# A change to a kernel

A Trainium2 kernel in raw Bass for eight cores. Each change is traced through the code before it is run; then its result is given, and at the end why.

## The inputs

From the reference program:

~~~python
D_MODEL = 1024
BATCH = 4
SEQ = 8192
DEPTH = 1
Q_BLOCK = 128
EPS = 1e-6
FOX_WIDTH = D_MODEL // 2
FOX_HEAD_DIM = 64
FOX_HEADS = FOX_WIDTH // FOX_HEAD_DIM
S5_WIDTH = D_MODEL // 2
S5_GROUP = 16
S5_GROUPS = S5_WIDTH // S5_GROUP
S5_STATE = 64
DT_MIN = 1e-3
DT_MAX = 1e-1
PROJ_SIZES = (FOX_WIDTH, FOX_WIDTH, FOX_WIDTH, FOX_HEADS, FOX_WIDTH,
              S5_WIDTH, S5_WIDTH,
              D_MODEL, D_MODEL)
PROJ_WIDTH = sum(PROJ_SIZES)
def setup_inputs(seed: int = 0) -> dict:
    key = jax.random.key(seed)
    ks = jax.random.split(key, 24)
    D, L, G, P, Cg = D_MODEL, DEPTH, S5_GROUPS, S5_STATE, S5_GROUP
    f32 = jnp.float32
    def nrm(k, shape, fan_in, s=1.0):
        return s * jax.random.normal(k, shape, f32) * fan_in ** -0.5
    x = jax.random.normal(ks[0], (BATCH, SEQ, D), f32)
    c = jax.random.normal(ks[1], (BATCH, D), f32)
    w_ada = nrm(ks[2], (L, D, 3 * D), D, 0.3)
    b_ada = 0.02 * jax.random.normal(ks[3], (L, 3 * D), f32)
    g_norm = 1.0 + 0.05 * jax.random.normal(ks[4], (L, D), f32)
    w_in = nrm(ks[5], (L, D, PROJ_WIDTH), D)
    b_f = 3.0 + 0.5 * jax.random.normal(ks[6], (L, FOX_HEADS), f32)
    n_idx = jnp.arange(P, dtype=f32)
    a_re = -0.5 + 0.01 * jax.random.normal(ks[7], (L, G, P), f32)
    a_im = jnp.broadcast_to(math.pi * n_idx, (L, G, P)) + 0.01 * jax.random.normal(ks[8], (L, G, P), f32)
    log_dt = jax.random.uniform(ks[9], (L, G), f32, math.log(DT_MIN), math.log(DT_MAX))
    b_re = nrm(ks[10], (L, G, P, Cg), 2 * Cg)
    b_im = nrm(ks[11], (L, G, P, Cg), 2 * Cg)
    c_re = nrm(ks[12], (L, G, Cg, P), 2 * P)
    c_im = nrm(ks[13], (L, G, Cg, P), 2 * P)
    d_skip = jax.random.normal(ks[14], (L, S5_WIDTH), f32)
    w_glu = nrm(ks[15], (L, S5_WIDTH, S5_WIDTH), S5_WIDTH)
    b_glu = 0.02 * jax.random.normal(ks[16], (L, S5_WIDTH), f32)
    w_up_a = nrm(ks[17], (L, FOX_WIDTH, D), FOX_WIDTH)
    w_up_b = nrm(ks[18], (L, S5_WIDTH, D), S5_WIDTH)
    w_out = nrm(ks[19], (L, D, D), D)
    g_final = 1.0 + 0.05 * jax.random.normal(ks[20], (D,), f32)
    return {"x": x, "c": c, "w_ada": w_ada, "b_ada": b_ada, "g_norm": g_norm,
            "w_in": w_in, "b_f": b_f, "a_re": a_re, "a_im": a_im, "log_dt": log_dt,
            "b_re": b_re, "b_im": b_im, "c_re": c_re, "c_im": c_im, "d_skip": d_skip,
            "w_glu": w_glu, "b_glu": b_glu, "w_up_a": w_up_a, "w_up_b": w_up_b,
            "w_out": w_out, "g_final": g_final}
~~~

## The kernel

This version passes the check below. Parts that the changes do not touch are left out, as marked.

~~~python
import math
import numpy as np
import ml_dtypes
from contextlib import ExitStack
import concourse.bass as bass
import concourse.mybir as mybir
from concourse.bass_utils import run_bass_kernel_spmd
F32 = mybir.dt.float32
BF16 = mybir.dt.bfloat16
I32 = mybir.dt.int32
AF = mybir.ActivationFunctionType
ALU = mybir.AluOpType
# ... lines 13 to 15 left out
NB = 8
NR = NB // 2
T = NB * 1024
PI = math.pi
C_Q, C_K, C_V, C_F, C_ZA, C_U, C_ZB, C_GA, C_GB = 0, 512, 1024, 1536, 1544, 2056, 2568, 3080, 4104
# ... lines 21 to 27 left out
class Steps:
    def __init__(self, K, eng, sem, name):
        self.eng = eng
        self.sem = sem
        self.n = 0
        self.at = Unknown() if K.counts is None else K.counts[name]
        self.named = K.named.setdefault(name, {})
    def done(self, ins, *names):
        ins.then_inc(self.sem, 1)
        self.n += 1
        for name in names:
            if name is not None:
                self.named[name] = self.n
    def note(self, name):
        self.named[name] = self.n
# ... lines 43 to 47 left out
def program(counts):
    nc = bass.Bass("TRN2", target_bir_lowering=False)
    K = Ctx()
    K.nc = nc
    K.counts = counts
    K.named = {}
    def din(name, shape, dt=F32):
        return nc.dram_tensor(name, list(shape), dt, kind="ExternalInput").ap()
    def dscr(name, shape, dt):
        return nc.dram_tensor(name, list(shape), dt, kind="Internal").ap()
    K.x = din("x", [T, D])
    K.cT = din("cT", [128, 8])
    K.w_ada = din("w_ada", [D, 3 * D])
    K.bada_col = din("bada_col", [128, 24])
    K.bgate_rep = din("bgate_rep", [128, D])
    K.gn_col = din("gn_col", [128, 8])
    K.w_in = din("w_in", [D, PW])
    K.bf_rep = din("bf_rep", [128, 64])
    K.w_glu = din("w_glu", [512, 512])
    K.bglu_col = din("bglu_col", [128, 4])
    K.w_up_a = din("w_up_a", [512, D])
    K.w_up_b = din("w_up_b", [512, D])
    K.w_out = din("w_out", [D, D])
    K.gfin_rep = din("gfin_rep", [128, D])
    K.s5_lam = din("s5_lam", [32, 2, 2, 64])
    K.s5_ldt = din("s5_ldt", [128, 32])
    K.s5_b = din("s5_b", [128, 32, 16])
    K.s5_c = din("s5_c", [512, 2, 2, 64])
    K.s5_d = din("s5_d", [128, 32])
    K.s5_bs = din("s5_bs", [128, 32, 16])
    K.s5_zrep = din("s5_zrep", [128, 3, 2048])
    K.ident_b = din("ident_b", [128, 128], BF16)
    K.ident_f = din("ident_f", [128, 128])
    K.tri_f = din("tri_f", [128, 128])
    K.msk_in = din("msk", [128, 2, 128], BF16)
    K.tri5_in = din("tri5", [128, 2, 128], BF16)
    K.tmask = din("tmask", [128, 128])
    K.nvec = din("nvec", [128, 4])
    K.ecol_in = din("ecol", [128, 320], BF16)
    K.erow_in = din("erowsel", [40, 1024], BF16)
    K.wj_in = din("wj", [128, 2])
    K.out = nc.dram_tensor("out", [T // 2, D], F32, kind="ExternalOutput").ap()
# ... lines 90 to 96 stand in the diff
    K.wb_upa = dscr("wb_upa", [128, 4, D], BF16)
    K.wb_upb = dscr("wb_upb", [128, 4, D], BF16)
    K.wb_out = dscr("wb_out", [128, 8, D], BF16)
    K.tab_c = dscr("tab_c", [2, 128, 2048], BF16)
    K.tab_s = dscr("tab_s", [2, 128, 4096], BF16)
    K.tab_e = dscr("tab_e", [2, 4096], F32)
    with ExitStack() as es:
        K.bar = es.enter_context(nc.semaphore("stage_done"))
        K.n_bar = 0
        def sb(name, shape, dt):
            return es.enter_context(nc.sbuf_tensor(name, list(shape), dt))
        K.cst = sb("cst", [128, 8], F32)
        K.id_b = sb("id_b", [128, 128], BF16)
        K.id_f = sb("id_f", [128, 128], F32)
        K.tri_fs = sb("tri_fs", [128, 128], F32)
        K.ones_f = sb("ones_f", [128, 128], F32)
        K.modc = sb("modc", [128, 24], F32)
        K.acol = sb("acol", [128, 8], F32)
        K.gate_bc = sb("gate_bc", [128, D], F32)
        K.G = sb("G", [128, NB * 8, 8], F32)
        K.Gend = sb("Gend", [128, NR, 8], F32)
        K.Gcar = sb("Gcar", [128, 8], F32)
        K.wj = sb("wj_s", [128, 2], F32)
        with ExitStack() as es5:
# ... lines 121 to 126 stand in the diff
        gate_stage(K)
# ... lines 128 to 139 left out
def front(K):
    nc = K.nc
    with ExitStack() as st:
        def sb(name, shape, dt):
            return st.enter_context(nc.sbuf_tensor(name, list(shape), dt))
        def ps(name, shape, dt):
            return st.enter_context(nc.psum_tensor(name, list(shape), dt))
        def sem(name):
            return st.enter_context(nc.semaphore(name))
        B = Ctx()
        B.xt = [sb(f"f_x{i}", [128, 4, D], F32) for i in range(3)]
        B.hn = [sb(f"f_hn{i}", [128, 4, D], BF16) for i in range(2)]
        B.hT = [sb(f"f_hT{i}", [128, 8, 512], BF16) for i in range(2)]
        B.junk = sb("f_junk", [128, D], BF16)
        B.ss = [sb(f"f_ss{i}", [128, 4], F32) for i in range(2)]
        B.rstd = [sb(f"f_rstd{i}", [128, 4], F32) for i in range(2)]
        B.wf = sb("f_wf", [128, 8, 8], BF16)
        B.bf_s = sb("f_bf", [128, 64], F32)
        B.lg = [sb(f"f_lg{i}", [128, 4, 8], F32) for i in range(4)]
        B.pfs = [sb(f"f_pfs{i}", [128, 2, 2, 8, 8], F32) for i in range(2)]
        B.pre = sb("f_pre", [128, 9, 8], F32)
        B.base = [sb(f"f_base{i}", [128, 8, 8], F32) for i in range(2)]
        B.cT16 = sb("f_cT16", [8, 1024], BF16)
        B.gcol = sb("f_gcol", [8, 1], F32)
        B.cT_s = sb("cT_s", [128, 8], F32)
        B.bada_s = sb("bada_s", [128, 24], F32)
        B.gn_s = sb("gn_s", [128, 8], F32)
        B.row = [sb(f"f_row{i}", [1, 256], F32) for i in range(2)]
        B.early = sb("f_early", [128, 2, 2048], F32)
        B.wa = [B.early[:, i, :].rearrange("p (k n) -> p k n", k=8) for i in range(2)]
        B.lam_in = sb("s5_lam_in", [32, 256], F32)
        B.ar = sb("s5_ar", [128, 32], F32)
        B.ai = sb("s5_ai", [128, 32], F32)
        B.dt_ = sb("s5_dt", [128, 32], F32)
        B.zr = sb("s5_zr", [128, 32], F32)
        B.zi = sb("s5_zi", [128, 32], F32)
        B.sm = [sb(f"s5_sm{i}", [128, 32], F32) for i in range(8)]
        (B.ZR, B.ZI, B.MAG, B.w1, B.w2, B.w3) = [sb("s5_" + nm, [128, 17, 32], F32) for nm in ("ZR", "ZI", "MAG", "w1", "w2", "w3")]
        B.SN = B.EI = B.w1
        B.CS = B.ER = B.w3
        B.ALR, B.ALI = B.w2, B.MAG
        B.CA16, B.CB16 = B.ZR, B.ZI
        B.sgn = sb("s5_sgn", [128, 1], F32)
        B.BB = sb("s5_BB", [128, 2, 32, 16], F32)
        B.Bn, B.Bs = B.BB[:, 0], B.BB[:, 1]
        B.dd = B.BB[:].rearrange("p a g c -> p (a g c)").rearrange("p (g n) -> p g n", g=8)
        pmq = [B.early[:, i, :].bitcast(BF16).rearrange("p (g n) -> p g n", g=32) for i in range(2)]
        B.Pm, B.Pp = pmq
        B.Qm = B.Pp
        B.c_in = sb("s5_cin", [128, 4, 256], F32)
        B.CrT = sb("s5_CrT", [128, 32, 16], F32)
        B.CiT = sb("s5_CiT", [128, 32, 16], F32)
        B.fr, B.fi, B.fa, B.ft = [sb("s5_" + nm, [128, 32], F32) for nm in ("fr", "fi", "fa", "ft")]
        B.ALRp, B.ALIp = B.w1[:, 0:8, :], B.w3[:, 0:8, :]
        B.uu = [sb(f"s5_u{i}", [128, 544], F32) for i in range(2)]
        B.u1, B.u2 = [u[:, 0:512].rearrange("p (g c) -> p g c", g=32) for u in B.uu]
        B.scr = B.uu[0][:].rearrange("p (i g) -> p i g", i=17)
        B.Dcol = sb("s5_Dcol", [128, 32], F32)
        B.tmask = sb("s5_tmask", [128, 128], F32)
        B.tt = B.c_in[:].rearrange("p s n -> p (s n)").rearrange("p (g n) -> p g n", g=8)
        B.zin = sb("s5c_zin", [128, 2, SW], F32)
        B.nv = sb("s5c_nv", [128, 4], F32)
# ... lines 202 to 401 left out
def front_scalar(K, B):
    a, pe, act, dve, pool = K.nc.scalar, B.pe, B.act, B.dve, B.pool
    th, sh, am1r = B.sm[0], B.sm[1], B.sm[2]
# ... lines 405 to 536 left out
def front_args_vector(K, B):
    v, pe, act, dve = K.nc.vector, B.pe, B.act, B.dve
    th, sh, am1r, am1i, rl2, kr, ki, tq = B.sm
# ... lines 540 to 573 left out
def front_powers_vector(K, B):
    v, act, dve = K.nc.vector, B.act, B.dve
    th, sh, am1r, am1i, rl2, kr, ki, tq = B.sm
# ... lines 577 to 706 left out
def front_slab_pool(K, B, s):
# ... lines 708 to 726 left out
    for k, (mg, sign) in enumerate(((B.inv, 1), (B.mag, 0))):
# ... lines 728 to 736 left out
        p.dma_start(out=K.tab_c[k, :, cs], in_=B.tA[:].rearrange("p g q -> p (g q)")).then_inc(B.tab_out, 16)
        p.dma_start(out=K.tab_s[k, :, 2 * s * SW:2 * (s + 1) * SW], in_=B.tB[:].rearrange("p g r q -> p (g r q)")).then_inc(B.tab_out, 16)
P2_AHEAD = 2
P2_DEFER = 6
P2_SLOTS = 5
P2_UNIT = [("q", 0), ("q", 1), ("k", 0), ("k", 1), ("v", 0), ("v", 1), ("k", 2), ("k", 3), ("v", 2), ("v", 3)]
# ... lines 743 to 748 stand in the diff
        for hl in range(2):
# ... lines 750 to 796 left out
def phase2(K):
    nc = K.nc
    with ExitStack() as st:
        def sb(name, shape, dt):
            return st.enter_context(nc.sbuf_tensor(name, list(shape), dt))
        def ps(name, shape, dt):
            return st.enter_context(nc.psum_tensor(name, list(shape), dt))
        def sem(name):
# ... lines 805 to 816 stand in the diff
        B.biasq = sb("p2_biasq", [128, 160, 8], F32)
        B.pT = [sb(f"p2_pT{i}", [128, 1024], BF16) for i in range(4)]
# ... lines 819 to 825 stand in the diff
        B.o4 = B.o[:].rearrange("p (b c) -> p b c", b=2)[:, :, 0:260].rearrange("p b (q c) -> p b q c", c=65)
        B.ring = []
        B.bank = {}
        B.mask_in = sem("p2_mask_in")
        B.w_in = [sem(f"p2_w_in{i}") for i in range(2)]
        B.h_in = [sem(f"p2_h_in{i}") for i in range(2)]
        B.c_in = [sem(f"p2_c_in{i}") for i in range(P2_SLOTS)]
        B.wo_in = sem("p2_wo_in")
# ... lines 834 to 840 stand in the diff
# ... lines 841 to 851 left out
def p2_load_hT(K, B, u):
# ... lines 853 to 856 left out
    for b in range(2):
        if u:
            s.wait_ge(B.pe.sem, B.pe.at["block", u - 1, b])
        s.dma_start(out=B.hT[b][:], in_=K.hT_d[2 * r + b]).then_inc(B.h_in[b], 16)
# ... lines 861 to 865 left out
# ... lines 866 to 872 stand in the diff
# ... lines 873 to 880 left out
    for hp in range(4):
        for p in range(NR):
# ... lines 883 to 893 left out
            if k < 8:
# ... lines 895 to 897 left out
                s.dma_start(out=B.wo32[:], in_=K.w_out[:, k * 128:(k + 1) * 128].rearrange("(kc p) n -> p kc n", p=128)).then_inc(B.wo_in, 16)
# ... lines 899 to 901 left out
            if p == 3 and 1 <= hp + 1 < 3:
                if hp == 0:
                    s.wait_ge(B.qkv_cast, 48)
                s.wait_ge(pe.sem, pe.at["block", (hp + 1) * NR - 1, 1])
# ... lines 906 to 910 left out
            if hp == 2 and p == 0:
                s.wait_ge(B.w_done, 1)
                s.dma_start(out=K.wu[:], in_=K.wb_in[:, :, C_U:C_U + 512]).then_inc(B.wu_in, 16)
            if hp == 3:
# ... lines 915 to 935 stand in the diff
def p2_take(K, B, key):
    t, act, dve = K.nc.tensor, B.act, B.dve
    k = len(B.ring)
    if k >= 2:
        old = B.ring[k - 2]
        t.wait_ge(dve.sem, dve.at["read", old])
        if old[0] == "p" and old[1] < NR:
            t.wait_ge(act.sem, act.at["read", old])
# ... lines 944 to 946 left out
def p2_piece(K, B, u, n):
# ... lines 948 to 951 left out
    key = ("p", u, tile)
    w = B.w[hp % 2]["qkv".index(what)]
    h = B.hT[b]
    if n == 0:
        t.wait_ge(B.w_in[hp % 2], 48 * (hp // 2 + 1))
# ... lines 957 to 973 left out
def p2_u_piece(K, B, n):
# ... lines 975 to 977 left out
    key = ("u", k, j)
# ... lines 979 to 989 left out
def p2_tensor(K, B):
# ... lines 991 to 999 left out
    for hp in range(4):
        for i in range(P2_N):
# ... lines 1002 to 1005 left out
            first, last = kt == 16 * sq, i == P2_LAST[sq, hl]
# ... lines 1007 to 1055 left out
def p2_scalar(K, B):
    a, pe, act, dve = K.nc.scalar, B.pe, B.act, B.dve
    for u in range(NR):
        for tile, (what, half) in enumerate(P2_UNIT):
            key = ("p", u, tile)
# ... lines 1061 to 1078 left out
def p2_evict(K, B, u, tile, whole):
    v, pe, dve = K.nc.vector, B.pe, B.dve
    what, half = P2_UNIT[tile]
    key = ("p", u, tile)
    p_t, slot = B.pb[B.bank[key]], u % P2_SLOTS
    v.wait_ge(pe.sem, pe.at[key])
    if not whole:
        v.wait_ge(B.act.sem, B.act.at["read", key])
# ... lines 1087 to 1093 left out
    else:
# ... lines 1095 to 1098 left out
        dve.done(v.tensor_scalar(out=dst[1][64:128, cs], in0=p_t[64:128, :], scalar1=by, scalar2=None, op0=ALU.mult), ("read", key))
def p2_u_evict(K, B, tile):
# ... lines 1101 to 1112 stand in the diff
        dve.done(v.memset(B.K[slot][0][64:128, :], 0.0))
    elif part == 1:
# ... lines 1115 to 1119 left out
def p2_y_evict(K, B, due):
# ... lines 1121 to 1124 left out
    if k >= 2:
        v.wait_ge(B.y_out[k % 2], 16 * (k // 2))
# ... lines 1127 to 1169 left out
def p2_pool(K, B):
# ... lines 1171 to 1180 left out
    for c0 in range(C_ZA, PW, 512):
        p.dma_start(out=K.wb_in[:, :, c0:c0 + 512], in_=K.w_in[:, c0:c0 + 512].rearrange("(kc p) n -> p kc n", p=128)).then_inc(B.w_cast, 16)
        n += 16
    for dst, src in ((K.wb_glu, K.w_glu), (K.wb_upa, K.w_up_a), (K.wb_upb, K.w_up_b)):
        p.dma_start(out=dst, in_=src.rearrange("(kc p) n -> p kc n", p=128)).then_inc(B.w_cast, 16)
# ... lines 1186 to 1188 left out
def s5_block(r, who):
    return 2 * r + (who == "A")
def s5_order():
    def sums(r):
        steps = []
        for who in "BA":
# ... lines 1195 to 1199 left out
            for sl in range(8):
                steps.append(("sum", r, who, sl))
                if sl >= 2:
                    steps.append(("p8", r, who, sl - 2))
# ... lines 1204 to 1210 stand in the diff
        pre = sum(step[0:3] in (("u", r + 1, "B"), ("ut", r + 1, "B")) for step in b)
        order += a[:1] + b[:4]
# ... lines 1213 to 1215 left out
        for i, step in enumerate(b[pre:]):
            while n < len(a) and (n - 9) * len(b[pre:]) <= i * len(a[9:]):
                order.append(a[n])
# ... lines 1219 to 1226 stand in the diff
        def sb(name, shape, dt):
            return st.enter_context(nc.sbuf_tensor(name, list(shape), dt))
        def ps(name, shape, dt):
            return st.enter_context(nc.psum_tensor(name, list(shape), dt))
        def sem(name):
# ... lines 1232 to 1239 stand in the diff
        B.Xp = sb("v_Xp", [128, 4096], BF16)
        B.yg = B.Xp
        B.XpT = sb("v_XpT", [128, 32, 128], BF16)
# ... lines 1243 to 1255 left out
        B.ring = {"f": [], "b": []}
# ... lines 1257 to 1264 stand in the diff
        B.dve = Steps(K, nc.vector, sem("v_dve"), "v_dve")
# ... lines 1266 to 1268 left out
        s5_scalar(K, B)
# ... lines 1270 to 1306 stand in the diff
    if k >= n:
        old = ring[k - n]
        steps = B.dve if old[0] in ("sum", "z") else B.act
        t.wait_ge(steps.sem, steps.at[("read",) + old])
    ring.append(step)
    B.bank[step] = banks[k % n]
    return banks[k % n]
def s5_tensor(K, B):
    t, pe, act, dve = K.nc.tensor, B.pe, B.act, B.dve
    for step in S5_ORDER:
# ... lines 1317 to 1335 stand in the diff
                ins = t.transpose(out=p[:, gg * 128:(gg + 1) * 128], in_=B.Ut[k % 2][:, i * 8 + gg, :], identity=K.id_b[:])
            pe.done(ins, step)
        elif kind == "sum":
            t.wait_ge(act.sem, act.at["read", "ut", r, who, i // 2])
            p = s5_take(K, B, "f", step)
            u_t, b_t = (B.UT[2], K.BA5p) if who == "B" else (B.UT[r % 2], K.BA5)
# ... lines 1342 to 1345 left out
        elif kind == "p8":
# ... lines 1347 to 1349 left out
            if r and who == "B" and i == 0:
                t.wait_ge(dve.sem, dve.at["carry", r - 1])
# ... lines 1352 to 1367 left out
        elif kind == "y":
            t.wait_ge(act.sem, act.at["read", "xp", r, "", i // 2])
# ... lines 1370 to 1383 stand in the diff
    x2 = B.gel[2 * (m % 3) + 1]
    a.wait_ge(dve.sem, dve.at["x3", r, m])
    act.done(a.activation(out=x2[:], in_=x2[:], func=AF.Tanh, scale=GC * 0.044715), ("tanh", r, m))
def s5_scalar(K, B):
    a, pe, act, dve = K.nc.scalar, B.pe, B.act, B.dve
    for step in S5_ORDER:
# ... lines 1390 to 1396 left out
        elif kind == "ut":
# ... lines 1398 to 1402 left out
            u_t = B.UT[2] if who == "B" else B.UT[r % 2]
# ... lines 1404 to 1409 left out
        elif kind == "y":
            xs = B.gel[2 * (i % 3)]
            a.wait_ge(pe.sem, pe.at[step])
            if i >= 3:
                a.wait_ge(dve.sem, dve.at["yg", r, i - 3])
            elif r:
                a.wait_ge(dve.sem, dve.at["yg", r - 1, 7])
# ... lines 1417 to 1422 stand in the diff
            if i == 0 and r:
# ... lines 1424 to 1433 left out
def s5_scaled(B, step):
    kind, r, who, i = step
    return (B.Xp if kind == "z" else B.SA if who == "A" else B.SP)[:, i * 512:(i + 1) * 512]
def s5_scale_vector(K, B, step, n):
# ... lines 1438 to 1445 stand in the diff
        v.wait_ge(pool.sem, pool.at["added", n - 2])
    s5_times(B, v, t1[:], t2[:], B.bank[step][:], s5_cos(tb[:, 0:256]), tb[:, 256:768], ("read",) + step)
    dve.note(("tab", n))
    dve.note(("products", n))
def s5_free_wait(K, B, e, step):
    kind, r, who, i = step
    if r and i == 0:
        e.wait_ge(B.pe.sem, B.pe.at[("yt", r - 1, "", 3) if kind == "z" else ("z", r - 1, "z", 7)])
def s5_carry_vector(K, B, r):
# ... lines 1455 to 1460 left out
    v.wait_ge(pe.sem, pe.at["p8", r, "A", 7])
# ... lines 1462 to 1478 left out
def s5_x3(K, B, r, m):
    v, dve = K.nc.vector, B.dve
    xs, x2 = B.gel[2 * (m % 3)], B.gel[2 * (m % 3) + 1]
    v.wait_ge(B.pool.sem, B.pool.at["x2", r, m])
    dve.done(v.scalar_tensor_tensor(out=x2[:], in0=x2[:], scalar=1.0 / 0.044715, in1=xs[:], op0=ALU.add, op1=ALU.mult), ("x3", r, m))
def s5_yg(K, B, r, m):
# ... lines 1485 to 1494 stand in the diff
    dve.done(v.memset(B.Xin8[:], 0.0))
    n = 0
    for step in S5_ORDER:
# ... lines 1498 to 1514 left out
def s5_pool(K, B):
    p, act, dve, pool = K.nc.gpsimd, B.act, B.dve, B.pool
    n = 0
    for step in S5_ORDER:
        kind, r, who, i = step
        if kind == "y":
            xs, x2 = B.gel[2 * (i % 3)], B.gel[2 * (i % 3) + 1]
            p.wait_ge(act.sem, act.at[("read",) + step])
# ... lines 1523 to 1529 left out
def gate_order():
    def gates(h):
        tiles = [("za", h, fc) for fc in range(4)]
        for fc in range(4):
            tiles += [("glu", h, fc), ("zb", h, fc)]
        return tiles
    order = gates(0)
# ... lines 1537 to 1543 stand in the diff
            order += gates(h + 1)
        order += [("o", h, e) for e in range(8)]
# ... lines 1546 to 1548 left out
def gate_stage(K):
    nc = K.nc
    with ExitStack() as st:
        def sb(name, shape, dt):
            return st.enter_context(nc.sbuf_tensor(name, list(shape), dt))
        def sem(name):
            return st.enter_context(nc.semaphore(name))
# ... lines 1556 to 1562 stand in the diff
        B.wgl = sb("g_wgl", [128, 4, 512], BF16)
# ... lines 1564 to 1569 left out
        B.merged = sb("g_merged", [128, 8, 512], BF16)
# ... lines 1571 to 1577 stand in the diff
        B.junk = sb("g_junk", [128, D], BF16)
# ... lines 1579 to 1586 left out
        B.gfin_in = sem("g_gfin_in")
# ... lines 1588 to 1596 stand in the diff
        B.x_in = [sem(f"g_x_in{i}") for i in range(4)]
# ... lines 1598 to 1608 left out
def gate_load_hT(K, B, h):
    s, (r, half) = K.nc.sync, divmod(h, 2)
    if h >= 2:
        s.wait_ge(B.pe.sem, B.pe.at["gb", h - 2, 7])
    s.dma_start(out=B.hT[h % 2][:], in_=K.hT_d[2 * r, :, :, half * 512:(half + 1) * 512]).then_inc(B.h_in[h % 2], 16)
def gate_load_y(K, B, h):
    s, (r, half) = K.nc.sync, divmod(h, 2)
# ... lines 1616 to 1623 stand in the diff
    s.dma_start(out=B.wza[:], in_=K.wb_in[:, :, C_ZA:C_ZA + 512]).then_inc(B.za_in, 16)
    gate_load_hT(K, B, 0)
    gate_load_y(K, B, 0)
    s.dma_start(out=B.wgl[:], in_=K.wb_glu).then_inc(B.gl_in, 16)
# ... lines 1628 to 1635 stand in the diff
    gate_load_hT(K, B, 1)
# ... lines 1637 to 1655 left out
def gate_take(K, B, tile):
# ... lines 1657 to 1663 stand in the diff
    return B.bank[tile]
def gate_tensor(K, B):
    t, pe, act, dve, pool = K.nc.tensor, B.pe, B.act, B.dve, B.pool
    for tile in GATE_ORDER:
        kind, h, i = tile
        h_t = B.hT[h % 2]
        if kind == "za" and i == 0:
            t.wait_ge(B.h_in[h % 2], 16 * (h // 2 + 1))
            if h == 0:
                t.wait_ge(B.za_in, 16)
        if kind == "glu" and i == 0:
            t.wait_ge(B.yb_in[h % 2], 16 * (h // 2 + 1))
# ... lines 1676 to 1683 stand in the diff
                t.wait_ge(dve.sem, dve.at["ready"])
                t.wait_ge(B.up_in, 32)
        if kind == "o" and i == 0:
            t.wait_ge(pool.sem, pool.at["merged", h, 7])
            if h == 0:
# ... lines 1689 to 1696 stand in the diff
            w, y = {"glu": (B.wgl, B.ybT), "ua": (B.wua, B.yag), "ub": (B.wub, B.ybg)}[kind]
            for kc in range(4):
# ... lines 1699 to 1704 left out
def gate_scalar(K, B):
    a, pe, act, dve = K.nc.scalar, B.pe, B.act, B.dve
# ... lines 1707 to 1716 stand in the diff
                a.wait_ge(dve.sem, dve.at["read", reader, h - 1, n - 2 + i])
# ... lines 1718 to 1723 left out
        elif kind == "o" and i % 2:
            jj, ss = i // 2, B.ss[h % 2]
            a.wait_ge(dve.sem, dve.at["read", "o", h, i])
# ... lines 1727 to 1733 left out
def gate_vector(K, B):
    v, pe, act, dve, pool = K.nc.vector, B.pe, B.act, B.dve, B.pool
    v.wait_ge(B.bgl_in, 16)
# ... lines 1737 to 1743 stand in the diff
            t1 = B.t[i % 2]
            if i == 0:
                v.wait_ge(B.ya_in[h % 2], 16 * (h // 2 + 1))
                if h >= 2:
                    v.wait_ge(pe.sem, pe.at["ua", h - 2, 7])
            v.wait_ge(act.sem, act.at[("read",) + tile])
# ... lines 1750 to 1753 left out
        elif kind == "zb":
            t1, t2 = B.t[2 * (i % 2)], B.t[2 * (i % 2) + 1]
            if i == 0 and h >= 2:
                v.wait_ge(pe.sem, pe.at["ub", h - 2, 7])
            v.wait_ge(B.yb_in[h % 2], 16 * (h // 2 + 1))
            v.wait_ge(act.sem, act.at[("read",) + tile])
# ... lines 1760 to 1764 left out
        elif kind in ("ua", "ub"):
            q = "ab".index(kind[1])
            if i >= 2:
# ... lines 1768 to 1776 stand in the diff
            fs = slice(fh * 512, (fh + 1) * 512)
# ... lines 1778 to 1790 left out
def gate_pool(K, B):
    p, pe, dve, pool = K.nc.gpsimd, B.pe, B.dve, B.pool
    for h in range(2 * NR):
        for fc in range(8):
            if fc == 0 and h:
                p.wait_ge(pe.sem, pe.at["o", h - 1, 7])
            p.wait_ge(dve.sem, dve.at["read", "ub", h, fc])
# ... lines 1798 to 1865 left out
def kernel(**inputs):
    NB = 8
# ... lines 1868 to 1876 left out
~~~

## The check

Each version is built for the chip and then run in the instruction-level simulator with its race detector on. The run must end, and the outputs must be finite and agree with the reference within bounds. A version can fail by a data race, a semaphore race, a deadlock, NaN or inf, wrong values, a read of memory that it has not written, or a refusal by the build. The simulator fills memory that was never written with NaN and refuses most reads of bytes that still belong to an earlier tile.

## Change 1, to the kernel above

~~~diff
--- before.py
+++ after.py
@@ -90,7 +90,8 @@
     K.hT_d = dscr("hT_d", [NB, 128, 8, 1024], BF16)
     K.yaT_d = dscr("yaT_d", [NR, 128, 4, 1024], BF16)
     K.ybT_d = dscr("ybT_d", [NR, 128, 4, 1024], BF16)
-    K.U_d = dscr("U_d", [U_AHEAD, 128, 32, 128], BF16)
+    K.U_d = dscr("U_d", [2, 128, 32, 128], BF16)
+    K.thga_d = dscr("thga_d", [2 * NR, 128, 8, 512], BF16)
     K.c_d = dscr("c_d", [NR, 8, 1024], BF16)
     K.wb_in = dscr("wb_in", [128, 8, PW], BF16)
     K.wb_glu = dscr("wb_glu", [128, 4, 512], BF16)
@@ -121,6 +122,9 @@
             K.T5, K.BA5, K.BA5p, K.CA5 = [es5.enter_context(nc.sbuf_tensor(name, [128, 32, 128], BF16)) for name in ("T5", "BA5", "BA5p", "CA5")]
             front(K)
             K.hT2 = [es5.enter_context(nc.sbuf_tensor(f"hT2_{i}", [128, 8, 1024], BF16)) for i in range(2)]
+            K.yo = [es5.enter_context(nc.sbuf_tensor(f"yo{i}", [128, 1024], BF16)) for i in range(2)]
+            K.y_out = [es5.enter_context(nc.semaphore(f"y_out{i}")) for i in range(2)]
+            K.U2 = [es5.enter_context(nc.sbuf_tensor(f"U2_{i}", [128, 32, 128], BF16)) for i in range(2)]
             K.wu = es5.enter_context(nc.sbuf_tensor("wu", [128, 8, 512], BF16))
             phase2(K)
             s5_stage(K)
@@ -743,6 +747,7 @@
 P2_PIECES = 8 * len(P2_UNIT)
 U_AHEAD = 4
 U_FROM = 50
+U_SEQ = [2, 3, 0, 1]
 def p2_tiles():
     tiles = []
     for sq in range(NR - 1, -1, -1):
@@ -805,12 +810,13 @@
             return st.enter_context(nc.semaphore(name))
         B = Ctx()
         B.Q = [[sb(f"Q{h}_{i}", [128, 1024], BF16) for h in "AB"] for i in range(P2_SLOTS)]
-        B.K2 = [sb(f"K_{i}", [128, 2, 2048], BF16) for i in range(P2_SLOTS)]
-        B.K = [[k[:, h, :] for h in range(2)] for k in B.K2]
-        B.Ut = B.K2[4 * NR % P2_SLOTS][:].rearrange("p h (g q) -> p (h g) q", q=128)
+        free = 4 * NR % P2_SLOTS
+        B.K = [[K.U2[1][:, 16 * h:16 * h + 16, :].rearrange("p g q -> p (g q)") for h in range(2)] if i == free else [sb(f"K{h}_{i}", [128, 2048], BF16) for h in "AB"] for i in range(P2_SLOTS)]
         B.V = [sb(f"V_{i}", [128, 16, 2, 65], BF16) for i in range(P2_SLOTS)]
         B.hT = K.hT2
-        B.w = [[sb(f"p2_{nm}{i}", [128, 8, 128], BF16) for nm in ("wq", "wk", "wv")] for i in range(2)]
+        w4 = K.U2[0][:].rearrange("p (w k) n -> p w k n", w=4)
+        w2 = [sb(f"p2_wv{i}", [128, 8, 128], BF16) for i in range(2)]
+        B.w = [[w4[:, 2 * i], w4[:, 2 * i + 1], w2[i][:]] for i in range(2)]
         B.msk = sb("p2_msk", [128, 2, 128], BF16)
         B.wo32 = sb("p2_wo32", [128, 8, 128], F32)
         B.wo16 = sb("p2_wo16", [128, 8, 128], BF16)
@@ -819,7 +825,7 @@
         B.rden = [sb(f"p2_rden{i}", [128, 2, 4], F32) for i in range(2)]
         B.zero = sb("p2_zero", [1, 260], BF16)
         B.y = [sb(f"p2_y{i}", [128, 2, 4, 128], BF16) for i in range(2)]
-        B.yo = [sb(f"p2_yo{i}", [128, 1024], BF16) for i in range(2)]
+        B.yo = K.yo
         B.s = [ps(f"p2_s{i}", [128, 1024], F32) for i in range(2)]
         B.o = ps("p2_o", [128, 1024], F32)
         B.pb = [ps(f"p2_b{i}", [128, 512], F32) for i in range(2)]
@@ -834,7 +840,7 @@
         B.wo_out = sem("p2_wo_out")
         B.w_cast = sem("p2_w_cast")
         B.qkv_cast = sem("p2_qkv_cast")
-        B.y_out = [sem(f"p2_y_out{i}") for i in range(2)]
+        B.y_out = K.y_out
         B.next_in = [sem(f"p2_next_in{i}") for i in range(2)]
         B.wu_in = sem("p2_wu_in")
         B.u_out = sem("p2_u_out")
@@ -866,7 +872,7 @@
 def p2_load_w(K, B, hp):
     s = K.nc.sync
     for w, c in zip(B.w[hp % 2], (C_Q, C_K, C_V)):
-        s.dma_start(out=w[:], in_=K.wb_in[:, :, c + hp * 128:c + (hp + 1) * 128]).then_inc(B.w_in[hp % 2], 16)
+        s.dma_start(out=w, in_=K.wb_in[:, :, c + hp * 128:c + (hp + 1) * 128]).then_inc(B.w_in[hp % 2], 16)
 def p2_sync(K, B):
     s, pe, dve, pool = K.nc.sync, B.pe, B.dve, B.pool
     p2_load_w(K, B, 0)
@@ -915,21 +921,19 @@
                 p2_u_sync(K, B, p)
             s.wait_ge(dve.sem, dve.at["y", hp, sq])
             s.dma_start(out=K.yaT_d[sq, :, hp, :], in_=B.yo[k % 2][:]).then_inc(B.y_out[k % 2], 16)
-    for q in range(2):
-        s.wait_ge(B.y_out[q], 16 * 2 * NR)
     s.wait_ge(B.wo_out, 128)
     for b in range(2):
         s.wait_ge(B.next_in[b], 16 * 3)
-    s.wait_ge(B.u_out, 16 * U_AHEAD)
+    s.wait_ge(B.u_out, 32)
 def p2_u_sync(K, B, p):
     s, pe, dve = K.nc.sync, B.pe, B.dve
-    for k in range(U_AHEAD + 2):
-        if p == (0 if k < 2 else p2_u_span(k - 2)):
-            s.wait_ge(pe.sem, pe.at["block", 4 * NR - 1, k] if k < 2 else pe.at["u block", k - 2])
-            s.dma_start(out=B.hT[k % 2][:], in_=K.hT_d[k + 1 if k % 2 == 0 else k - 1]).then_inc(B.next_in[k % 2], 16)
-        if 2 <= k and p == p2_u_span(k - 2):
-            s.wait_ge(dve.sem, dve.at["read", ("u", k - 2, 7)])
-            s.dma_start(out=K.U_d[k - 2], in_=B.Ut).then_inc(B.u_out, 16)
+    for n, k in enumerate(U_SEQ + [U_AHEAD, 1]):
+        if p == (0 if n < 2 else p2_u_span(n - 2)):
+            s.wait_ge(pe.sem, pe.at["block", 4 * NR - 1, n] if n < 2 else pe.at["u block", n - 2])
+            s.dma_start(out=B.hT[n % 2][:], in_=K.hT_d[k + 1 if k % 2 == 0 else k - 1]).then_inc(B.next_in[n % 2], 16)
+            if n in (2, 3):
+                s.wait_ge(dve.sem, dve.at["read", ("u", n - 2, 7)])
+                s.dma_start(out=K.U_d[n - 2], in_=K.U2[1][:]).then_inc(B.u_out, 16)
 def p2_u_span(k):
     i = max(i for i in range(P2_N) if 64 * k + 63 in p2_u_due(3, i))
     return NR - 1 - P2_TILES[i][0]
@@ -1101,12 +1105,15 @@
     v, pe, dve = K.nc.vector, B.pe, B.dve
     k, j = divmod(tile, 8)
     key = ("u", k, j)
+    u_t = K.U2[0 if k == 2 else 1]
     if tile == 0:
         v.wait_ge(pe.sem, pe.at["pv", 2, P2_LAST[0, 1]])
-    if k and j == 0:
-        v.wait_ge(B.u_out, 16 * k)
+    if k in (1, 3) and j == 0:
+        v.wait_ge(B.u_out, 16 * (1 if k == 1 else 2))
+    if k == 2 and j == 0:
+        v.wait_ge(pe.sem, pe.at["block", 4 * NR - 1, 1])
     v.wait_ge(pe.sem, pe.at[key])
-    dve.done(v.tensor_copy(out=B.Ut[:, :, j * 16:(j + 1) * 16], in_=B.pb[B.bank[key]][:].rearrange("p (g c) -> p g c", g=32)), ("read", key))
+    dve.done(v.tensor_copy(out=u_t[:, :, j * 16:(j + 1) * 16], in_=B.pb[B.bank[key]][:].rearrange("p (g c) -> p g c", g=32)), ("read", key))
 def p2_clear(K, B, slot, part):
     v, dve = K.nc.vector, B.dve
     if part == 0:
@@ -1204,7 +1211,8 @@
         return steps + [("p8", r, "A", 6), ("p8", r, "A", 7)]
     def outputs(r):
         return ([("carry", r, "", 0)] + [("z", r, "z", sl) for sl in range(8)] + [("xp", r, "", g8) for g8 in range(4)]
-                + [("y", r, "", sl) for sl in range(8)] + [("ge", r, "", 0)] + [("yt", r, "", fc) for fc in range(4)])
+                + [("y", r, "", sl) for sl in range(6)] + [("yt", r, "", 0)] + [("y", r, "", sl) for sl in (6, 7)]
+                + [("yt", r, "", 1), ("ge", r, "", 0), ("yt", r, "", 2), ("yt", r, "", 3)])
     order = sums(0)
     for r in range(NR):
         a, b = outputs(r), sums(r + 1) if r + 1 < NR else []
@@ -1219,8 +1227,17 @@
                 n += 1
             order.append(step)
         order += a[n:]
+    for r in range(NR):
+        first, last = order.index(("carry", r, "", 0)), order.index(("yt", r, "", 3))
+        span, merged = order[first:last + 1], []
+        for n, step in enumerate(span):
+            merged.append(step)
+            for m in range(16 * n // len(span), 16 * (n + 1) // len(span)):
+                merged.append(("ga", r, m % 2, m // 2))
+        order[first:last + 1] = merged
     return order
 S5_ORDER = s5_order()
+V_TABS = 3
 def s5_stage(K):
     nc = K.nc
     with ExitStack() as st:
@@ -1232,8 +1249,10 @@
             return st.enter_context(nc.semaphore(name))
         B = Ctx()
         B.hT, B.wu = K.hT2, K.wu
-        B.tabs = [sb(f"v_tab{i}", [128, 768], BF16) for i in range(4)]
-        B.Ut = [sb(f"v_Ut{i}", [128, 32, 128], BF16) for i in range(2)]
+        B.tabs = [sb(f"v_tab{i}", [128, 768], BF16) for i in range(V_TABS)]
+        B.wg = sb("v_wg", [128, 8, 128], BF16)
+        B.tho = sb("v_tho", [128, 512], BF16)
+        B.Ut = K.U2
         B.UT = [sb(f"v_UT{i}", [128, 32, 128], BF16) for i in range(3)]
         B.SA = sb("v_SA", [128, 4096], BF16)
         B.SP = sb("v_SP", [128, 4096], BF16)
@@ -1257,8 +1276,10 @@
         B.bank = {}
         B.const_in = sem("v_const_in")
         B.h_in = [sem(f"v_h_in{i}") for i in range(2)]
-        B.tab_in = [sem(f"v_tab_in{i}") for i in range(4)]
+        B.tab_in = [sem(f"v_tab_in{i}") for i in range(V_TABS)]
         B.u_in = [sem(f"v_u_in{i}") for i in range(2)]
+        B.wg_in = sem("v_wg_in")
+        B.th_out = sem("v_th_out")
         B.yb_out = sem("v_yb_out")
         B.pe = Steps(K, nc.tensor, sem("v_pe"), "v_pe")
         B.act = Steps(K, nc.scalar, sem("v_act"), "v_act")
@@ -1270,37 +1291,52 @@
         s5_vector(K, B)
         s5_pool(K, B)
         stage_end(K)
-def s5_load_hT(K, B, k):
-    if U_AHEAD + 2 <= k < NB:
-        K.nc.sync.wait_ge(B.pe.sem, B.pe.at["block", k - 2])
-        K.nc.sync.dma_start(out=B.hT[k % 2][:], in_=K.hT_d[k + 1 if k % 2 == 0 else k - 1]).then_inc(B.h_in[k % 2], 16)
+def s5_load_hT(K, B, k, done):
+    K.nc.sync.wait_ge(B.pe.sem, B.pe.at[done])
+    K.nc.sync.dma_start(out=B.hT[k % 2][:], in_=K.hT_d[k + 1 if k % 2 == 0 else k - 1]).then_inc(B.h_in[k % 2], 16)
 def s5_sync(K, B):
     s, pe, act, dve = K.nc.sync, B.pe, B.act, B.dve
-    for k in range(2):
-        s.dma_start(out=B.Ut[k][:], in_=K.U_d[k]).then_inc(B.u_in[k], 16)
     s.dma_start(out=B.e128[:], in_=K.tab_e.rearrange("t (s q) -> s t q", s=8)).then_inc(B.const_in, 16)
     s.dma_start(out=B.ecol[:], in_=K.ecol_in).then_inc(B.const_in, 16)
     s.dma_start(out=B.erws[:], in_=K.erow_in).then_inc(B.const_in, 16)
     s.dma_start(out=B.tri5[:], in_=K.tri5_in).then_inc(B.const_in, 16)
-    n = 0
-    for kind, r, who, i in S5_ORDER:
-        if kind == "u" and i == 0:
-            s5_load_hT(K, B, s5_block(r, who) + 1)
+    n = m = 0
+    for step in S5_ORDER:
+        kind, r, who, i = step
+        if kind == "u" and i == 7 and who == "B" and r + 1 < NR:
+            s5_load_hT(K, B, 2 * r + 2, step)
+        if kind == "ga":
+            if m:
+                old = ("ga", (m - 1) // 16, (m - 1) % 2, (m - 1) // 2 % 8)
+                s.wait_ge(act.sem, act.at[("read",) + old])
+                s.dma_start(out=K.thga_d[2 * old[1] + old[2], :, old[3], :], in_=B.tho[:]).then_inc(B.th_out, 16)
+                if m % 16 == 0:
+                    s5_load_hT(K, B, 2 * r + 1, old)
+            if m % 2 == 0:
+                if m:
+                    s.wait_ge(pe.sem, pe.at[old])
+                s.dma_start(out=B.wg[:], in_=K.wb_in[:, :, C_GA + i * 128:C_GA + (i + 1) * 128]).then_inc(B.wg_in, 16)
+            m += 1
         if kind == "sum" and i == 4 and s5_block(r, who) + 2 < U_AHEAD:
             k = s5_block(r, who)
             s.wait_ge(pe.sem, pe.at["ut", r, who, 3])
-            s.dma_start(out=B.Ut[k % 2][:], in_=K.U_d[k + 2]).then_inc(B.u_in[k % 2], 16)
+            s.dma_start(out=B.Ut[k % 2][:], in_=K.U_d[k]).then_inc(B.u_in[k % 2], 16)
         if kind in ("sum", "z"):
             which = 1 if kind == "z" else 0
-            if n >= 4:
-                s.wait_ge(dve.sem, dve.at["tab", n - 4])
-            s.dma_start(out=B.tabs[n % 4][:, 0:256], in_=K.tab_c[which, :, i * 256:(i + 1) * 256]).then_inc(B.tab_in[n % 4], 16)
-            s.dma_start(out=B.tabs[n % 4][:, 256:768], in_=K.tab_s[which, :, i * 512:(i + 1) * 512]).then_inc(B.tab_in[n % 4], 16)
+            if n >= V_TABS:
+                s.wait_ge(dve.sem, dve.at["tab", n - V_TABS])
+            s.dma_start(out=B.tabs[n % V_TABS][:, 0:256], in_=K.tab_c[which, :, i * 256:(i + 1) * 256]).then_inc(B.tab_in[n % V_TABS], 16)
+            s.dma_start(out=B.tabs[n % V_TABS][:, 256:768], in_=K.tab_s[which, :, i * 512:(i + 1) * 512]).then_inc(B.tab_in[n % V_TABS], 16)
             n += 1
         if kind == "yt" and i == 3:
             s.wait_ge(act.sem, act.at["yt", r, "", 3])
             s.dma_start(out=K.ybT_d[r], in_=B.ybT[:]).then_inc(B.yb_out, 16)
+    s.wait_ge(act.sem, act.at["read", "ga", NR - 1, 1, 7])
+    s.dma_start(out=K.thga_d[2 * NR - 1, :, 7, :], in_=B.tho[:]).then_inc(B.th_out, 16)
+    s.wait_ge(B.th_out, 16 * 16 * NR)
     s.wait_ge(B.yb_out, 16 * NR)
+    for q in range(2):
+        s.wait_ge(K.y_out[q], 16 * 2 * NR)
 def s5_take(K, B, which, step):
     t, ring, banks = K.nc.tensor, B.ring[which], B.PF if which == "f" else B.PB
     k, n = len(ring), len(banks)
@@ -1317,19 +1353,26 @@
         kind, r, who, i = step
         if kind == "u":
             k = s5_block(r, who)
-            if i == 0 and k >= U_AHEAD + 2:
-                t.wait_ge(B.h_in[k % 2], 16 * ((k - U_AHEAD) // 2))
+            if i == 0 and k > U_AHEAD:
+                t.wait_ge(B.h_in[k % 2], 16 * (k // 2 if who == "A" else (k - U_AHEAD) // 2))
             p = s5_take(K, B, "f", step)
             for kc in range(8):
                 ins = t.matmul(p[:], lhsT=B.hT[k % 2][:, kc, :].rearrange("p (n j) -> p j n", j=8)[:, i, :], rhs=B.wu[:, kc, :], start=(kc == 0), stop=(kc == 7))
             pe.done(ins, step)
-            if i == 7:
-                pe.note(("block", k))
+        elif kind == "ga":
+            if who == 0:
+                t.wait_ge(B.wg_in, 16 * (8 * r + i + 1))
+            if who == i == 0 and 0 < r < NR - 2:
+                t.wait_ge(B.h_in[1], 16 * r)
+            p = s5_take(K, B, "f", step)
+            for kc in range(8):
+                ins = t.matmul(p[:], lhsT=B.wg[:, kc, :], rhs=B.hT[1][:, kc, who * 512:(who + 1) * 512], start=(kc == 0), stop=(kc == 7))
+            pe.done(ins, step)
         elif kind == "ut":
             k = s5_block(r, who)
-            if i == 0 and k < U_AHEAD:
-                t.wait_ge(B.u_in[k % 2], 16 * (k // 2 + 1))
-            elif i == 0:
+            if i == 0 and 2 <= k < U_AHEAD:
+                t.wait_ge(B.u_in[k % 2], 16)
+            elif i == 0 and k >= U_AHEAD:
                 t.wait_ge(act.sem, act.at["read", "u", r, who, 7])
             p = s5_take(K, B, "b", step)
             for gg in range(8):
@@ -1370,14 +1413,14 @@
             p = s5_take(K, B, "f", step)
             for gg in range(4):
                 g = i * 4 + gg
-                t.matmul(p[:, gg * 128:(gg + 1) * 128], lhsT=B.UT[r % 2][:, g, :], rhs=K.T5[:, g, :], start=True, stop=False)
-                ins = t.matmul(p[:, gg * 128:(gg + 1) * 128], lhsT=B.XpT[:, g, :], rhs=K.CA5[:, g, :], start=False, stop=True)
+                t.matmul(p[:, gg * 128:(gg + 1) * 128], lhsT=B.UT[r % 2][:, g, :], rhs=K.T5[:, g, :].rearrange("p (j c) -> p c j", j=8), start=True, stop=False)
+                ins = t.matmul(p[:, gg * 128:(gg + 1) * 128], lhsT=B.XpT[:, g, :], rhs=K.CA5[:, g, :].rearrange("p (j c) -> p c j", j=8), start=False, stop=True)
             pe.done(ins, step)
         elif kind == "yt":
-            t.wait_ge(dve.sem, dve.at["yg", r, 7])
+            t.wait_ge(dve.sem, dve.at["yg", r, 2 * i + 1])
             p = s5_take(K, B, "b", step)
             for j in range(8):
-                ins = t.transpose(out=p[:, j * 128:(j + 1) * 128], in_=B.yg[:, j * 512 + i * 128:j * 512 + (i + 1) * 128], identity=K.id_b[:])
+                ins = t.transpose(out=p[:, j * 128:(j + 1) * 128], in_=B.yg[:, i * 1024:(i + 1) * 1024].rearrange("p (c j) -> p j c", j=8)[:, j, :], identity=K.id_b[:])
             pe.done(ins, step)
 def s5_tanh(K, B, r, m):
     a, act, dve = K.nc.scalar, B.act, B.dve
@@ -1417,6 +1460,12 @@
             act.done(a.activation(out=xs[:], in_=B.bank[step][:], func=AF.Copy), ("read",) + step)
             if i:
                 s5_tanh(K, B, r, i - 1)
+        elif kind == "ga":
+            m = 16 * r + 2 * i + who
+            if m:
+                a.wait_ge(B.th_out, 16 * m)
+            a.wait_ge(pe.sem, pe.at[step])
+            act.done(a.activation(out=B.tho[:], in_=B.bank[step][:], func=AF.Tanh, scale=0.5), ("read",) + step)
         elif kind == "ge":
             s5_tanh(K, B, r, 7)
         elif kind == "yt":
@@ -1438,8 +1487,8 @@
     v, pe, dve, pool = K.nc.vector, B.pe, B.dve, B.pool
     kind, r, who, i = step
     t1, t2 = B.tmp[2 * (n % 2)], B.tmp[2 * (n % 2) + 1]
-    tb = B.tabs[n % 4]
-    v.wait_ge(B.tab_in[n % 4], 32 * (n // 4 + 1))
+    tb = B.tabs[n % V_TABS]
+    v.wait_ge(B.tab_in[n % V_TABS], 32 * (n // V_TABS + 1))
     v.wait_ge(pe.sem, pe.at[step])
     dve.settle()
     if n >= 2:
@@ -1485,10 +1534,7 @@
     v, dve = K.nc.vector, B.dve
     xs, x2 = B.gel[2 * (m % 3)], B.gel[2 * (m % 3) + 1]
     v.wait_ge(B.act.sem, B.act.at["tanh", r, m])
-    out = B.yg[:].rearrange("p (j g c) -> p j g c", j=8, g=32)
-    for gg in range(4):
-        gs = slice(gg * 128, (gg + 1) * 128)
-        dve.done(v.scalar_tensor_tensor(out=out[:, :, m * 4 + gg, :], in0=x2[:, gs].rearrange("p (j c) -> p j c", j=8), scalar=1.0, in1=xs[:, gs].rearrange("p (j c) -> p j c", j=8), op0=ALU.add, op1=ALU.mult), ("yg", r, m))
+    dve.done(v.scalar_tensor_tensor(out=B.yg[:, m * 512:(m + 1) * 512], in0=x2[:], scalar=1.0, in1=xs[:], op0=ALU.add, op1=ALU.mult), ("yg", r, m))
 def s5_vector(K, B):
     v, pe, act, dve = K.nc.vector, B.pe, B.act, B.dve
     dve.done(v.memset(B.xrow[:], 0.0))
@@ -1537,7 +1583,7 @@
     for h in range(2 * NR):
         for fc in range(9):
             if fc < 8:
-                order += [("ga", h, fc), ("gb", h, fc)]
+                order += [("gb", h, fc)]
             if fc:
                 order += [("ua", h, fc - 1), ("ub", h, fc - 1)]
         if h + 1 < 2 * NR:
@@ -1556,7 +1602,7 @@
         B = Ctx()
         B.wza = sb("g_wza", [128, 8, 512], BF16)
         B.wzb = sb("g_wzb", [128, 8, 512], BF16)
-        B.wga = sb("g_wga", [128, 8, 1024], BF16)
+        B.thga = [sb(f"g_thga{i}", [128, 8, 512], BF16) for i in range(2)]
         B.wgb = sb("g_wgb", [128, 8, 1024], BF16)
         B.wua = sb("g_wua", [128, 4, 1024], BF16)
         B.wub = sb("g_wub", [128, 4, 1024], BF16)
@@ -1571,7 +1617,7 @@
         B.tha = [sb(f"g_tha{i}", [128, 512], BF16) for i in range(2)]
         B.thl = [sb(f"g_thl{i}", [128, 512], BF16) for i in range(2)]
         B.thb = [sb(f"g_thb{i}", [128, 512], BF16) for i in range(2)]
-        B.thg = [[sb(f"g_thg{q}{i}", [128, 512], BF16) for i in range(2)] for q in "ab"]
+        B.thgb = [sb(f"g_thgb{i}", [128, 512], BF16) for i in range(2)]
         B.t = [sb(f"g_t{i}", [128, 512], F32) for i in range(4)]
         B.m = [[sb(f"g_m{q}{i}", [128, 512], F32) for i in range(2)] for q in "ab"]
         B.x = [sb(f"g_x{i}", [128, D], F32) for i in range(4)]
@@ -1588,9 +1634,10 @@
         B.za_in = sem("g_za_in")
         B.zb_in = sem("g_zb_in")
         B.gl_in = sem("g_gl_in")
-        B.ga_in = [sem(f"g_ga_in{i}") for i in range(2)]
+        B.gb_in = [sem(f"g_gb_in{i}") for i in range(2)]
         B.up_in = sem("g_up_in")
         B.o_in = sem("g_o_in")
+        B.th_in = [sem(f"g_th_in{i}") for i in range(2)]
         B.h_in = [sem(f"g_h_in{i}") for i in range(2)]
         B.ya_in = [sem(f"g_ya_in{i}") for i in range(2)]
         B.yb_in = [sem(f"g_yb_in{i}") for i in range(2)]
@@ -1616,8 +1663,10 @@
     if h >= 2:
         s.wait_ge(B.dve.sem, B.dve.at["ybg", h - 2, 3])
         s.wait_ge(B.pe.sem, B.pe.at["glu", h - 2, 3])
+        s.wait_ge(B.dve.sem, B.dve.at["read", "ua", h - 2, 7])
     s.dma_start(out=B.yaT[h % 2][:], in_=K.yaT_d[r, :, :, half * 512:(half + 1) * 512]).then_inc(B.ya_in[h % 2], 16)
     s.dma_start(out=B.ybT[h % 2][:], in_=K.ybT_d[r, :, :, half * 512:(half + 1) * 512]).then_inc(B.yb_in[h % 2], 16)
+    s.dma_start(out=B.thga[h % 2][:], in_=K.thga_d[h]).then_inc(B.th_in[h % 2], 16)
 def gate_sync(K, B):
     s, dve = K.nc.sync, B.dve
     s.dma_start(out=B.bgl[:], in_=K.bglu_col).then_inc(B.bgl_in, 16)
@@ -1628,8 +1677,7 @@
     s.dma_start(out=B.wzb[:], in_=K.wb_in[:, :, C_ZB:C_ZB + 512]).then_inc(B.zb_in, 16)
     for q in range(2):
         qs = slice(q * 512, (q + 1) * 512)
-        s.dma_start(out=B.wga[:, :, qs], in_=K.wb_in[:, :, C_GA + q * 512:C_GA + (q + 1) * 512]).then_inc(B.ga_in[q], 16)
-        s.dma_start(out=B.wgb[:, :, qs], in_=K.wb_in[:, :, C_GB + q * 512:C_GB + (q + 1) * 512]).then_inc(B.ga_in[q], 16)
+        s.dma_start(out=B.wgb[:, :, qs], in_=K.wb_in[:, :, C_GB + q * 512:C_GB + (q + 1) * 512]).then_inc(B.gb_in[q], 16)
         if q == 0:
             s.dma_start(out=B.wua[:], in_=K.wb_upa).then_inc(B.up_in, 16)
             s.dma_start(out=B.wub[:], in_=K.wb_upb).then_inc(B.up_in, 16)
@@ -1657,7 +1705,7 @@
     t, k = K.nc.tensor, len(B.ring)
     if k >= GATE_BANKS:
         old = B.ring[k - GATE_BANKS]
-        steps = B.act if old[0] in ("glu", "ga", "gb") else B.dve
+        steps = B.act if old[0] in ("glu", "gb") else B.dve
         t.wait_ge(steps.sem, steps.at[("read",) + old])
     B.ring.append(tile)
     B.bank[tile] = B.PF[k % GATE_BANKS]
@@ -1676,8 +1724,8 @@
             if h == 0:
                 t.wait_ge(B.gl_in, 16)
                 t.wait_ge(B.zb_in, 16)
-        if kind == "ga" and h == 0 and i % 4 == 0:
-            t.wait_ge(B.ga_in[i // 4], 32)
+        if kind == "gb" and h == 0 and i % 4 == 0:
+            t.wait_ge(B.gb_in[i // 4], 16)
         if kind == "ua" and i == 0:
             t.wait_ge(dve.sem, dve.at["ybg", h, 3])
             if h == 0:
@@ -1689,8 +1737,8 @@
                 t.wait_ge(B.o_in, 16)
         p = gate_take(K, B, tile)
         fs = slice(i * 128, (i + 1) * 128)
-        if kind in ("za", "zb", "ga", "gb"):
-            w = {"za": B.wza, "zb": B.wzb, "ga": B.wga, "gb": B.wgb}[kind]
+        if kind in ("za", "zb", "gb"):
+            w = {"za": B.wza, "zb": B.wzb, "gb": B.wgb}[kind]
             for kc in range(8):
                 ins = t.matmul(p[:], lhsT=w[:, kc, fs], rhs=h_t[:, kc, :], start=(kc == 0), stop=(kc == 7))
         elif kind in ("glu", "ua", "ub"):
@@ -1707,10 +1755,10 @@
     a.wait_ge(dve.sem, dve.at["bgl"])
     for tile in GATE_ORDER:
         kind, h, i = tile
-        if kind in ("za", "zb", "glu", "ga", "gb"):
-            out = {"za": B.tha, "zb": B.thb, "glu": B.thl, "ga": B.thg[0], "gb": B.thg[1]}[kind][i % 2]
-            reader = {"za": "za", "zb": "zb", "glu": "gl", "ga": "ua", "gb": "ub"}[kind]
-            n = 8 if kind in ("ga", "gb") else 4
+        if kind in ("za", "zb", "glu", "gb"):
+            out = {"za": B.tha, "zb": B.thb, "glu": B.thl, "gb": B.thgb}[kind][i % 2]
+            reader = {"za": "za", "zb": "zb", "glu": "gl", "gb": "ub"}[kind]
+            n = 8 if kind == "gb" else 4
             if i >= 2:
                 a.wait_ge(dve.sem, dve.at["read", reader, h, i - 2])
             elif h:
@@ -1737,7 +1785,7 @@
     dve.done(v.tensor_scalar(out=B.bgl[:], in0=B.bgl[:], scalar1=0.5, scalar2=None, op0=ALU.mult), "bgl")
     for tile in GATE_ORDER:
         kind, h, i = tile
-        if kind == "ga" and h == i == 0:
+        if kind == "gb" and h == i == 0:
             v.wait_ge(B.up_in, 32)
             dve.done(v.tensor_scalar(out=B.wua[:], in0=B.wua[:], scalar1=4.0, scalar2=None, op0=ALU.mult), "ready")
         if kind == "za":
@@ -1768,9 +1816,13 @@
                 v.wait_ge(pool.sem, pool.at["merged", h, i - 2])
             elif h:
                 v.wait_ge(pool.sem, pool.at["merged", h - 1, 6 + i])
-            v.wait_ge(act.sem, act.at["read", "g" + kind[1], h, i])
+            if kind == "ub":
+                v.wait_ge(act.sem, act.at["read", "gb", h, i])
+            elif i == 0:
+                v.wait_ge(B.th_in[h % 2], 16 * (h // 2 + 1))
+            th = B.thgb[i % 2][:] if q else B.thga[h % 2][:, i, :]
             v.wait_ge(pe.sem, pe.at[tile])
-            dve.done(v.scalar_tensor_tensor(out=B.m[q][i % 2][:], in0=B.thg[q][i % 2][:], scalar=1.0, in1=B.bank[tile][:], op0=ALU.add, op1=ALU.mult), ("read",) + tile)
+            dve.done(v.scalar_tensor_tensor(out=B.m[q][i % 2][:], in0=th, scalar=1.0, in1=B.bank[tile][:], op0=ALU.add, op1=ALU.mult), ("read",) + tile)
         elif kind == "o":
             jj, fh = divmod(i, 2)
             x = B.x[jj]
~~~

### Trace

1. Hunks in diff order.
   - `U_d` shrinks to 2 slots and `thga_d` is new.
   - `K.yo`, `K.y_out` and `K.U2` move to `es5`.
   - `U_SEQ = [2, 3, 0, 1]` is new.
   - Phase 2: K slot 1 and `wq`/`wk` now alias `U2[1]` and `U2[0]`. `p2_load_w`, `p2_u_sync` and `p2_u_evict` change with them.
   - `s5_order`: `yt` steps move earlier and 16 `ga` steps per r are merged in.
   - S5: three table slots, new `wg`/`tho`, new `hT` loads, new waits, and a new y/yg column layout.
   - Gate: the `ga` matmuls and `wga` go away, and `thga` is loaded from DRAM.

2. Phase 2 aliases. `free = 4 * NR % P2_SLOTS` is 16 % 5 = 1. `U2[1]` is [128, 32, 128], so `16 * h:16 * h + 16` gives two [128, 2048] views, as large as the old K halves. `w4` is [128, 4, 8, 128], and `w4[:, 2 * i]` is [128, 8, 128]. Phase 2's byte sum is unchanged: 8 + 8 KiB move into `U2`, and 4 KiB into `yo`.

3. U blocks by hand. `U_SEQ + [4, 1]` gives:
   - n=0, block 2: hT[0] <- hT_d[3]
   - n=1, block 3: hT[1] <- hT_d[2]
   - n=2, block 0: hT[0] <- hT_d[1]
   - n=3, block 1: hT[1] <- hT_d[0]
   - n=4, block 4: hT[0] <- hT_d[5]
   - n=5, block 1: hT[1] <- hT_d[0]

   Each `next_in` gets three increments, matching `16 * 3`.

   Blocks 2 and 3 go through `U2[1]` to `U_d[0]` and `U_d[1]`; block 0 stays in `U2[0]` and block 1 in `U2[1]`. Is `U2[1]` overwritten before its store has read it? k=1 waits `u_out` 16 and k=3 waits 32. The second store follows `read u 1 7`, itself behind the first wait, so no other increment can meet the 16. Is `U2[0]` still read as weights? `pe.at["block", 4 * NR - 1, 1]` is the last block's end. Both close.

4. `y_out` waits. The removed end-of-phase waits reappear at the end of `s5_sync`: 16 stores over two semaphores is 8 each, or 128, which is `16 * 2 * NR`. `yo` lives in `es5` until then, and gate reads `yaT_d` only afterwards.

5. S5 start. `ut` for blocks 0 and 1 has no wait now; DVE wrote `U2` in phase 2, before the stage end. Blocks 2 and 3 are loaded by `in_=K.U_d[k]` for k = 0, 1 after `ut` i=3, and PE waits `u_in[k % 2]` at 16. The contents match: U_d[0] is block 2.

6. The `ga` buffers. `wg` is reloaded at even m after `pe.at[old]`, and PE waits `16 * (8 * r + i + 1)`, one load in flight. `tho` is rewritten only after `th_out` reaches 16*m. `s5_take` sends a displaced `ga` to `B.act`, where `("read",) + step` is recorded. These orders hold.

7. The operand `hT[1]`. `ga` of r reads `B.hT[1]`, which must hold hT_d[2r], i.e. block 2r+1. For r=0 that is n=5 of step 3. Later loads come only from `if m % 16 == 0: s5_load_hT(K, B, 2 * r + 1, old)`:
   - m=16 (first `ga` of r=1): block 3, `h_in[1]` = 16
   - m=32 (first `ga` of r=2): block 5, `h_in[1]` = 32
   - m=48 (first `ga` of r=3): block 7, `h_in[1]` = 48

   The other call, `2 * r + 2`, is even and feeds `h_in[0]`. For r=1, PE waits `16 * r` = 16 at its first `ga`, and sync issues that load at the same step, after the last `ga` of r=0. This closes.

8. Who else reads `hT[1]`? The `u` steps of the odd blocks ≥ 4. For block 5, (r=2, A), PE has `t.wait_ge(B.h_in[k % 2], 16 * (k // 2 if who == "A" else ...))`: `h_in[1]` ≥ 32. Where does that step stand in `S5_ORDER`? The lines appending `u` inside `sums` are left out, but `pre` counts ("u", r + 1, "B") within `b = sums(r + 1)`. The PE branch for `who == "A"` and U_AHEAD = 4 leave block 5 needing a `u`, and `outputs` holds none. So `u(2, A)` lies in `sums(2)`, merged with `outputs(1)`. All of `b` is appended before the r=2 pass begins with `a[:1]`, the carry of r=2. The first `ga` of r=2 is merged only after that carry.

9. Can sync reach m=32 ahead of PE? Sync walks the same order. Before the carry of r=2 it meets eight `("sum", 2, "A", i)` steps. With V_TABS = 3, the table load for i=3 waits `dve.at["tab", n - 3]`, which is the DVE product of sum (2, A, 0). That product waits `pe.at[step]`, and PE issues that sum only after `ut` and `u` of (2, A), on its in-order queue. PE stands at `u(2, A, 0)` waiting for 32 with `h_in[1]` at 16. Sync stands before the load that would raise it. Neither moves.

10. A second view of the same cycle. `a[9:]` has 17 steps, so `yt(1, 3)`, n=25, comes out when 16·len(b[pre:]) ≤ 17·i, near the end of `sums(2)`. The 16 `ga` steps of r=1 spread up to it, so some follow `u(2, A)` on PE. The load waits `pe.at[old]` with old = ga(1, 1, 7), the last of them. Even without the table waits, PE could not reach that `ga` while it waits on the load.

11. Does the first half fare better? For r=0, `sums(1)` covers blocks 2 and 3, which have no `u`, so nothing conflicts there. `u(2, B)` is block 4: `k > U_AHEAD` is false, and hT[0] was filled by n=4. `u(3, B)` waits `h_in[0]` 16, which its load gives. Only the A blocks close the circle.

12. Layout of y and yg. The `rearrange("p (j c) -> p c j", j=8)` puts column g*128 + c*8 + j into `yg`; `yt` i takes 1024 columns, eight groups, and picks j at stride 8, giving 128 channels in order g, c. `yt` i needs groups up to 8i+7, which is `yg` m = 2i+1. `tanh` m is issued at y m+1 or `ge`, and the new places respect that.

13. Space and gate. S5 grows by 5.5 KiB (yo 4, wg 2, tho 1, tabs -1.5); several allocations are left out, so the total cannot be formed. Gate shrinks by 2 KiB. `thga[h % 2]` is reloaded after `read ua h - 2 7`, and DVE waits `th_in` at 16 * (h // 2 + 1), so its slots are ordered.

14. Weighing. The printed waits order the phase 2 aliases, the `ga` buffers and the gate loads. The fault is certain on every schedule: PE at `u(2, A, 0)` waits for `h_in[1]` to reach 32, while the only load that brings it there stands behind that PE step, both through the table waits and through the last `ga` of r=1. A space refusal is possible but unsupported by a total. The forecast is a deadlock, found as a stopped run.

Verdict before the run: it deadlocks (chance of passing: 4 in 100).

### Result

The version deadlocked.

~~~text
DeadlockException: Deadlock detected!
simulate(): machine quiescent with 5 timeline(s) still parked — deadlock:
  Core 0: SP waits for ACT, ACT waits for PE, PE waits for SP.
  Core 0: SP is stuck at I-24617 (EventSemaphore, just before kernel.py:1312): v_act (Sem157) is 83 and must be >= 89. ACT I-27546 (Activation, kernel.py:1439) would add 1, but comes 1 instruction after I-27545, where ACT is stuck; 140 more instructions would add to it.
  Core 0: ACT is stuck at I-27545 (EventSemaphore, just before kernel.py:1439): v_pe (Sem156) is 168 and must be >= 169. PE I-25960 (Matmult, kernel.py:1360) would add 1, but comes 9 instructions after I-25951, where PE is stuck; 183 more instructions would add to it.
  Core 0: PE is stuck at I-25951 (EventSemaphore, just before kernel.py:1360): v_h_in1 (Sem147) is 16 and must be >= 32. SP I-24666 (DMACopy, kernel.py:1296) would add 16, but comes 49 instructions after I-24617, where SP is stuck; 1 more instruction would add to it.
  Core 0: DVE is stuck at I-28373 (EventSemaphore, just before kernel.py:1532): v_pool (Sem159) is 66 and must be >= 67. PL I-28924 (TensorTensor, kernel.py:1569) would add 1, but comes 1 instruction after I-28923, where PL is stuck; 61 more instructions would add to it.
  Core 0: PL is stuck at I-28923 (EventSemaphore, just before kernel.py:1569): v_act (Sem157) is 83 and must be >= 86. ACT I-27546 (Activation, kernel.py:1439) would add 1, but comes 1 instruction after I-27545, where ACT is stuck; 140 more instructions would add to it.
~~~

## Trying a fix

Steps 9 and 10 found the cycle. PE waits for `v_h_in1` 32, it being 16; SP's load stands 49 instructions on. SP itself is parked for `v_act` 89, which ACT reaches only through PE, whose 168 must become 169. Needed: one `hT[1]` owner at a time.

~~~diff
--- before.py
+++ after.py
@@ -1229,5 +1229,6 @@
         order += a[n:]
     for r in range(NR):
-        first, last = order.index(("carry", r, "", 0)), order.index(("yt", r, "", 3))
+        first, stop = order.index(("carry", r, "", 0)), ("u", r + 1, "A", 0)
+        last = order.index(stop) - 1 if stop in order else order.index(("yt", r, "", 3))
         span, merged = order[first:last + 1], []
         for n, step in enumerate(span):
@@ -1304,4 +1305,6 @@
     for step in S5_ORDER:
         kind, r, who, i = step
+        if kind == "u" and i == 0 and who == "A":
+            s5_load_hT(K, B, 2 * r + 1, ("ga", r - 1, 1, 7))
         if kind == "u" and i == 7 and who == "B" and r + 1 < NR:
             s5_load_hT(K, B, 2 * r + 2, step)
@@ -1311,5 +1314,5 @@
                 s.wait_ge(act.sem, act.at[("read",) + old])
                 s.dma_start(out=K.thga_d[2 * old[1] + old[2], :, old[3], :], in_=B.tho[:]).then_inc(B.th_out, 16)
-                if m % 16 == 0:
+                if m == 16:
                     s5_load_hT(K, B, 2 * r + 1, old)
             if m % 2 == 0:
~~~

All `ga` steps of r=1 and r=2 now precede `u` of the next A block, and SP issues that block's load there, after the last `ga` has read `hT[1]`. The counts on `h_in[1]` stay 16, 32, 48, each new load ordered after the earlier waits. No buffer grows, and the build reached simulation. The denser `ga` run in the shared banks, and the gate stage and output values not yet reached, are the remaining risk; a pass is likely. Chance of passing: 84 in 100.

The patched version passed the check.

The run confirms that the patched version passes in the simulator; it was not run on a chip. The patch cures the fault. The `ga` steps of r = 1 and 2 now end just before `u(r + 1, A, 0)`, so they no longer spread to `yt` 3, and nothing on PE stands between the last `ga` and the wait for the load. No hunk was tested alone.

## Why change 1 failed

The rule comes from the code and the message: neither the load itself nor any wait ahead of it on its own queue may need a step that stands behind the load's consumer.

Before the change only `u` steps read `hT` in this stage. The load of a block was issued at the first `u` of the block before it and waited for `block` of k - 2, so it always preceded its own consumer. Change 1 issued the load of block 5 at the first `ga` of r = 2, which comes after `u(2, A, 0)`, and let `ga` steps of r = 1 follow that `u` step, though SP waits for them before it reaches the load.

A chip would hang too (not run): the Trainium skill's page on debugging hangs lists unsatisfiable semaphore waits as a cause.

The trace in hindsight. The forecast before the first run was right, and steps 8 to 10 decided it. Step 9 stops sync at a table load; the message finds SP parked before a `thga_d` store, waiting for ACT, and step 10's "some follow `u(2, A)` on PE" explains that wait. Step 8 inferred the place of `u` from left-out lines of `sums`; the result supports it. The runs also settle step 13's space doubt, since the kernel was built and simulated. `u(3, A)`, needing 48, had the same circle waiting; the patched version covers it, as its load of block 7 is issued just before that step and waits for the last `ga` of r = 2.

To carry over. When a shared step order gains work that frees a buffer and triggers its reload, find each consumer of the reload in that order. Check that no wait of the load, and no wait ahead of it on its in-order queue, needs a step that stands behind that consumer.
